# A change to a kernel

A Trainium2 kernel in raw Bass. Each change is traced through the code before it is run; then its result is given, and at the end why.

## The inputs

From the reference program:

~~~python
D_MODEL = 1024
BATCH = 1
SEQ = 256
DEPTH = 2
CHUNK = 64
Q_BLOCK = 128
ROPE_THETA = 500000.0
HEAD_DIM = 64
MLA_HEADS = 8
DIFF_HEADS = 4
FOX_HEADS = 4
D_MIX = (MLA_HEADS + DIFF_HEADS + FOX_HEADS) * HEAD_DIM
MLA_Q_RANK = 384
MLA_KV_RANK = 256
MLA_NOPE = 64
MLA_ROPE = 32
MLA_V = HEAD_DIM
DIFF_QK = HEAD_DIM // 2
DIFF_V = HEAD_DIM
DIFF_ROT = DIFF_QK // 4
DIFF_W = DIFF_HEADS * HEAD_DIM
FOX_W = FOX_HEADS * HEAD_DIM
IN_SPLITS = (MLA_Q_RANK, MLA_KV_RANK, MLA_ROPE,
             DIFF_W, DIFF_W, DIFF_W,
             FOX_W, FOX_W, FOX_W, FOX_HEADS)
IN_COLS = MLA_Q_RANK + MLA_KV_RANK + MLA_ROPE + 3 * DIFF_W + 3 * FOX_W + FOX_HEADS
N_EXPERTS = 16
N_GROUPS = 4
GROUP_SIZE = N_EXPERTS // N_GROUPS
TOP_K = 2
D_EXPERT = 512
DEEPNORM_ALPHA = (2 * DEPTH) ** 0.25
DEEPNORM_BETA = (8 * DEPTH) ** -0.25
LN_EPS = 1e-5
RMS_EPS = 1e-6
NEG_INF = -1e30
F32 = jnp.float32
D_FF = 2816
FFN_RESIDUAL = 0.5
SSD_HEADS = 16
SSD_HEAD_DIM = 64
SSD_GROUPS = 2
WINDOW = 128
def setup_inputs(seed=0):
    out = dict(first_inputs(seed))
    for name, value in second_inputs(seed + 1).items():
        if name != "x":
            out[name + "_2"] = value
    return out
def setup_inputs(seed=0):
    import zlib
    import numpy as np
    out = dict(_drawn_inputs(seed))
    spreads = {}
    factors = {'mla_q_norm_g': 8.0,
     'mla_kv_norm_g': 3.213,
     'diff_lam_k1': 3.323,
     'diff_subln_g': 2.715,
     'mem_norm_2': 7.332,
     'mem_knorm_2': 8.0,
     'ssd_conv_b_2': 3.858,
     'attn_bqkv_2': 4.569,
     'attn_qnorm_2': 7.84,
     'attn_knorm_2': 8.0,
     'attn_sinks_2': 18.825,
     'attn_bo_2': 4.142,
     'xattn_norm_2': 8.0,
     'xattn_qnorm_2': 8.0}
    for name, (base, spread) in spreads.items():
        noise = np.random.default_rng([zlib.crc32(name.encode()), seed]).standard_normal(out[name].shape)
        drawn = base * np.exp(spread * noise) if base else spread * noise
        out[name] = jnp.asarray(drawn.astype(out[name].dtype))
    for name, factor in factors.items():
        out[name] = (out[name] * factor).astype(out[name].dtype)
    return out
~~~

## The kernel

This version passes the check below. Parts that the changes do not touch are left out, as marked.

~~~python
from collections import Counter, namedtuple
from contextlib import ExitStack
import math
import numpy as np
import concourse.bass as bass
from concourse import mybir
F32 = mybir.dt.float32
F32R = mybir.dt.float32r
I32 = mybir.dt.int32
ACT = mybir.ActivationFunctionType
ALU = mybir.AluOpType
AXX = mybir.AxisListType.X
D, T, DEPTH, HD = 1024, 256, 2, 64
# ... lines 14 to 37 left out
def mask_constants():
    k = np.arange(256)
    q1 = 128 + np.arange(128)
# ... lines 41 to 107 left out
    return sum(c for _, c in ROWS[stage])
def plan_moving(K, N, wide=512):
    out = []
    for n0 in range(0, N, wide):
# ... lines 112 to 117 left out
def pack_moving(W, wide=512):
    K, N = W.shape
# ... lines 120 to 259 left out
    def tick(self, *keys, sem=None, by=1):
        sem = sem or self.name
        self.n[sem] += by
        for key in keys:
            self.K.at[key] = Mark(sem, self.n[sem])
        return self.K.sem[sem], by
# ... lines 266 to 268 left out
    def need(self, *keys):
        out = []
        for key in keys:
            if key is None or self.dry:
                continue
            if isinstance(key, list):
                out += self.need(*key)
                continue
            sem, value = key if isinstance(key, Mark) else self.K.at[key]
            if value > self.seen.get(sem, 0):
                self.seen[sem] = value
                out.append((self.K.sem[sem], value))
        return out
# ... lines 282 to 294 left out
        after = Counter(c.n)
# ... lines 296 to 335 left out
def run(steps):
    for _ in steps:
        pass
# ... lines 339 to 367 left out
def even_odd(ap, w):
    return ap.rearrange("p (s b d) -> p b s d", b=2, d=w)
PAIRS = [(0, 1), (2, 3)]
class Kernel:
    def __init__(self, nc, ctx, d):
# ... lines 373 to 377 left out
        self.lo = [sb(f"lo{i}", CW, F32R) for i in range(NR)]
        self.thi = sb("thi", 8 * T, F32R)
        self.tlo = sb("tlo", 8 * T, F32R)
        self.ahi = sb("ahi", 4 * T, F32R)
# ... lines 382 to 388 stand in the diff
        self.maskr = sb("maskr", 640, F32R)
        self.identr = self.maskr[:, 0:128]
        self.st = sb("st", 288)
# ... lines 392 to 395 left out
        self.bank = [ctx.enter_context(nc.psum_tensor(f"bank{i}", [128, 512], F32)) for i in range(8)]
# ... lines 397 to 411 left out
        self.first = {}
# ... lines 413 to 424 left out
    def row(self, stage, name):
        a, b = row_at(stage, name)
        return self.rows[:, a:b]
    def x(self, tt):
        return self.X[:, tt * D:(tt + 1) * D]
# ... lines 430 to 444 left out
    def split_act(self, a, c, part=None):
# ... lines 446 to 450 left out
        for p, (x, y) in [*enumerate(((0, n // 2), (n // 2, n)))][slice(None) if part is None else slice(part, part + 1)]:
            for w in c.need(("ld", i, p), ("used", i - NR) if i >= NR else None):
                a.wait_ge(*w)
            a.activation(self.hi[i % NR][:, x:y], self.stage[(2 * i + p) % (2 * NS)][:, :y - x], ACT.Copy).then_inc(
                *c.tick(("hi", i, p), sem="hi"))
    def split_dve(self, v, c, part=None):
# ... lines 457 to 466 left out
                *c.tick(("lo", i, p), sem="lo"))
    def pieces(self, c, name, Kd, N, wide=512, part=slice(None)):
        kt = Kd // 128
        for n0, w, k0, n in plan_moving(Kd, N, wide)[part]:
# ... lines 471 to 473 left out
    def rounded(key):
        return tuple({"lo": "hi", "qlo": "qhi"}.get(x, x) for x in key)
    def moving_pe(self, t, c, S, name, Kd, N, ready, free, src=None, turned=False, pairs=PAIRS, wide=512, quarters=None,
# ... lines 477 to 482 left out
        for n0, w, k0, n in plan:
# ... lines 484 to 540 left out
    def pair_pe(self, t, c, S, name, f, bank, ready, free, turned=False):
        i = c.chunk(name)
        hi, lo = self.hi[i % NR], self.lo[i % NR]
# ... lines 544 to 564 left out
        hi, lo = self.hi[i % NR], self.lo[i % NR]
# ... lines 566 to 578 left out
    def turn_pe(self, t, c, S, tag, src, kts, ready, free, b0=4, strip=None):
        strip = strip or (lambda tt, k: src(tt)[:, k * 128:(k + 1) * 128])
        for n, k0 in enumerate(range(0, kts, 2)):
            kk = min(2, kts - k0)
            bank = self.bank[b0 + n % 4]
            for w in c.need(ready, free[n]):
                t.wait_ge(*w)
            for j in range(kk):
                for tt in range(2):
                    m = t.transpose(bank[:, j * T + tt * 128:j * T + tt * 128 + 128],
                                    strip(tt, k0 + j), self.ident)
            m.then_inc(*c.tick((S, tag, "tp", n)))
    def turn_act(self, a, c, S, tag, kts, scale=None, free=None, hi=None, b0=4, part=slice(None), wrap=4):
        hi = self.thi if hi is None else hi
        for n, k0 in [*enumerate(range(0, kts, 2))][part]:
            kk = min(2, kts - k0)
            bank = self.bank[b0 + n % wrap]
            for w in c.need((S, tag, "tp", n), free):
                a.wait_ge(*w)
            if scale is None:
                a.activation(hi[:, k0 * T:(k0 + kk) * T], bank[:, :kk * T], ACT.Copy).then_inc(
                    *c.tick((S, tag, "hi", n)))
            else:
                for j in range(kk):
                    a.activation(hi[:, (k0 + j) * T:(k0 + j + 1) * T], bank[:, j * T:(j + 1) * T], ACT.Copy,
                                 scale=self.vec(scale, k0 + j)).then_inc(*c.tick((S, tag, "hi", n)))
    def turn_dve(self, v, c, S, tag, kts, scale=None, free=None, hi=None, lo=None, b0=4, part=slice(None), wrap=4):
        hi = self.thi if hi is None else hi
        lo = self.tlo if lo is None else lo
        for n, k0 in [*enumerate(range(0, kts, 2))][part]:
            kk = min(2, kts - k0)
            bank = self.bank[b0 + n % wrap]
            for w in c.need((S, tag, "hi", n), free):
                v.wait_ge(*w)
            if scale is None:
                sl = slice(k0 * T, (k0 + kk) * T)
                v.tensor_tensor(lo[:, sl], bank[:, :kk * T], hi[:, sl].bitcast(F32), ALU.subtract).then_inc(
                    *c.tick((S, tag, "lo", n)))
            else:
                for j in range(kk):
                    sl = slice((k0 + j) * T, (k0 + j + 1) * T)
                    v.scalar_tensor_tensor(lo[:, sl], bank[:, j * T:(j + 1) * T], self.vec(scale, k0 + j),
                                           hi[:, sl].bitcast(F32), ALU.mult, ALU.subtract).then_inc(
                        *c.tick((S, tag, "lo", n)))
    @staticmethod
    def turned(S, tag, kts=8):
        return [(S, tag, "lo", n) for n in range((kts + 1) // 2)]
# ... lines 626 to 632 left out
        st = self.ln_st(tt)
# ... lines 634 to 639 left out
    def ln_pow(self, g, c, S, shift=False):
        for tt in range(2):
# ... lines 642 to 644 left out
            g.tensor_tensor(st[:, 15:16], st[:, 14:15], self.c("half")[:, :1], ALU.pow).then_inc(*c.tick((S, "rstd", tt)))
# ... lines 646 to 650 left out
        st = self.ln_st(0)
        v.tensor_scalar(st[:, 17:18], st[:, 12:13], -1.0, None, ALU.mult).then_inc(*c.tick((S, "mean")))
    def ln_scaled_act(self, a, c, S, src):
        st = self.ln_st(0)
# ... lines 655 to 657 left out
    def ln_scaled(self, v, c, S, src, tts=(0, 1)):
        for tt in tts:
# ... lines 660 to 671 left out
    def ln_turn_pe(self, t, c, S, tag, before, src, free, tts=(0, 1)):
        for tt in tts:
# ... lines 674 to 697 left out
        for tt in range(2):
            self.rms_act(a, c, S, ("n", tt), src[tt], 1, D, ready[tt], 64 + 8 * tt, junk)
    def rms_x_dve(self, v, c, S, src, out):
        for tt in range(2):
# ... lines 702 to 707 left out
        for tt in range(2):
# ... lines 709 to 717 left out
        for m, part in enumerate(self.blocks(n)):
# ... lines 719 to 724 left out
    def heads_act(self, a, c, S, tag, n, width, dst, banks, p0=0, free=None):
        for m, part in enumerate(self.blocks(n)):
            if m % 2 == 0:
# ... lines 728 to 730 left out
                a.activation(dst[p0:p0 + width, i0:i0 + len(part) * 128],
                             self.bank[banks[m % len(banks)]][0:width, :len(part) * 128], ACT.Copy).then_inc(
                    *c.tick((S, tag, "ev", m)))
    def heads_dve(self, v, c, S, tag, n, width, dst, banks, p0=0, free=None):
        for m, part in enumerate(self.blocks(n)):
# ... lines 736 to 742 left out
    def heads(self, S, tag, n):
        return [(S, tag, "ev", m) for m in range(len(self.blocks(n)))]
# ... lines 745 to 752 left out
    def strips_act(self, a, c, S, tag, dst, bank, free=None):
        for w in c.need((S, tag, "tp"), free):
            a.wait_ge(*w)
        a.activation(dst[:, 0:2 * T], self.bank[bank][:, :], ACT.Copy).then_inc(*c.tick((S, tag, "ev")))
    def strips_dve(self, v, c, S, tag, dst, bank, free=None):
        for w in c.need((S, tag, "tp"), free):
            v.wait_ge(*w)
        v.tensor_copy(dst[:, 0:2 * T], self.bank[bank][:, :]).then_inc(*c.tick((S, tag, "ev")))
# ... lines 761 to 770 left out
    def attention_pe(self, t, c, S, units, ready, free, sc, pt, lean=False, order=None):
        for u, p in order or self.parts(len(units)):
# ... lines 773 to 775 left out
            if p == 0:
# ... lines 777 to 780 left out
                for j in range(H if "scores" in unit else 0):
# ... lines 782 to 787 left out
                    if j % per == per - 1:
                        m.then_inc(*c.tick((S, "scores", u, j // per)))
                if "banked" in unit:
                    m.then_inc(*c.tick((S, "scores", u, 0), (S, "scores", u, 1)))
# ... lines 792 to 800 left out
            elif p == 4 and "turned" in unit:
                bank = self.bank[PAIRS[u % 2][0]]
                apart = unit.get("apart", 0)
# ... lines 804 to 831 left out
    def attention_dve(self, v, c, S, units, pt, st2=None, lean=False, order=None, sc=None):
        for u, p in order or self.parts(len(units)):
# ... lines 834 to 838 left out
            if p == 1:
                for i in range((H + per - 1) // per):
# ... lines 841 to 845 left out
                    if "scores" in unit:
                        for w in c.need(c.last):
                            v.wait_ge(*w)
                        v.tensor_scalar(b[:, hs], m[:, hs], -scale, None, ALU.mult).then_inc(*c.tick((S, "bias", u, i)))
                for w in c.need(c.last) if "banked" in unit else ():
                    v.wait_ge(*w)
                if "shift" in unit:
# ... lines 853 to 855 left out
                    v.tensor_tensor(b, unit["shift"], m, ALU.subtract).then_inc(*c.tick((S, "bias", u, 0), (S, "bias", u, 1)))
                elif "sink" in unit:
                    v.scalar_tensor_tensor(r3(m, H // 2), r3(m, H // 2), scale, unit["sink"], ALU.mult, ALU.max).then_inc(
# ... lines 859 to 861 left out
                    v.tensor_tensor(r3(x, H // 2), unit["sink"], r3(m, H // 2), ALU.subtract).then_inc(*c.tick())
                    v.tensor_scalar(b, m, -1.0, None, ALU.mult).then_inc(*c.tick((S, "bias", u, 0), (S, "bias", u, 1)))
                elif "banked" in unit:
                    v.tensor_scalar(b, m, -scale, None, ALU.mult).then_inc(*c.tick((S, "bias", u, 0), (S, "bias", u, 1)))
# ... lines 866 to 880 left out
            elif p == 4 and "turned" in unit:
# ... lines 882 to 886 left out
                v.tensor_copy(hi, bank).then_inc(*c.tick(self.rounded(done)))
# ... lines 888 to 890 left out
            elif "turned" in unit:
                pass
            elif p == 3:
                if "sink" in unit:
                    for w in c.need((S, "expx", u)):
                        v.wait_ge(*w)
                    v.tensor_tensor(s, s, x, ALU.add).then_inc(*c.tick())
                for w in c.need((S, "exp", u), c.last):
                    v.wait_ge(*w)
# ... lines 900 to 904 left out
                for n in range(1, H * nt // 4):
                    for w in c.need((S, "pT", u, n), (S, "o", u - 2) if u > 1 else None):
                        v.wait_ge(*w)
                    v.tensor_copy(pt[u % 2][:, n * 512:(n + 1) * 512], self.bank[4 + n][:, :]).then_inc(
# ... lines 909 to 931 left out
    def attention_act(self, a, c, S, units, sc, pt, order=None):
        for u, p in order or self.parts(len(units)):
# ... lines 934 to 938 left out
            if p == 2:
                if "sink" in unit:
                    for w in c.need((S, "bias", u, 0)):
                        a.wait_ge(*w)
                    a.activation(x, x, ACT.Exp).then_inc(*c.tick((S, "expx", u)))
                for j in range(H):
# ... lines 945 to 947 left out
                    a.activation(sc[u % 2][:, j * nk:(j + 1) * nk], ps, ACT.Exp, bias=b[:, j:j + 1], scale=scale,
                                 accum_out=s[:, j:j + 1]).then_inc(*c.tick((S, "exp", u), (S, "exp", u, 2 * j // H)))
            elif p == 3:
                for n in range(2 if "turned" in unit else 1):
                    for w in c.need((S, "pT", u, n), (S, "o", u - 2) if u > 1 else None):
                        a.wait_ge(*w)
                    a.activation(pt[u % 2][:, n * 512:(n + 1) * 512], self.bank[4 + n][:, :], ACT.Copy).then_inc(
                        *c.tick((S, "pt", u, n)))
            yield
    def gated_pe(self, t, c, S, name, plan, ready, turned, free4, free0, aside=None, quad=False):
# ... lines 958 to 994 left out
    def gated_act(self, a, c, S, name, plan, at, gate=False, aside=None, quad=False):
        sil, val = self.room(at, T, 4), self.room(at + 4 * T, T, 4)
        for kind, f in plan:
# ... lines 998 to 1001 left out
            for f in self.strips_then(f, quad):
# ... lines 1003 to 1010 left out
                a.activation(self.ahi[:, sl], val[f % 4], ACT.Copy).then_inc(*c.tick((S, "ahi", f)))
            if aside:
                aside(f)
    def gated_pool(self, g, c, S, plan, at, gate, aside=None):
# ... lines 1015 to 1022 left out
    def gated_dve(self, v, c, S, name, plan, at, gate=False, aside=None, quad=False):
# ... lines 1024 to 1047 left out
    def wide_pe(self, t, c, S, plan, at, ready, free, held, aside=None):
        _, val = self.wide_rooms(at)
        last = max(f for k, f in plan if k == "gu") // 2
# ... lines 1051 to 1116 left out
    def wide_act(self, a, c, S, plan, at, scaled=True, aside=None):
        sil, _ = self.wide_rooms(at)
        last = max(f for k, f in plan if k == "gu") // 2
# ... lines 1120 to 1141 left out
    def wide_dve(self, v, c, S, plan, at, scaled=True, aside=None):
        sil, val = self.wide_rooms(at)
        last = max(f for k, f in plan if k == "gu") // 2
# ... lines 1145 to 1170 left out
    def add_dve(self, v, c, S, name, pair_turn, bias=None, split=True):
        turn, n0, w, full = pair_turn
# ... lines 1173 to 1176 left out
        for tt in range(2):
# ... lines 1178 to 1187 left out
        for _ in self.pieces(c, name, D, D):
# ... lines 1189 to 1193 left out
        for tt in range(2):
# ... lines 1195 to 1212 left out
        for tt in range(2):
# ... lines 1214 to 1222 left out
        for tt in range(2):
# ... lines 1224 to 1244 left out
        for tt in range(2):
# ... lines 1246 to 1249 left out
        for _ in range(5):
# ... lines 1251 to 1258 left out
        for tt in range(2):
# ... lines 1260 to 1276 left out
        R = {"proj": proj, "q": self.room(q_at, 768, 2),
             "v": self.room(q_at + 3072, 512, 2), "att": self.room(at, 1024, 4),
             "qT": self.room(at + 4096, 8 * T), "kT": self.room(at + 6144, 8 * T),
             "fqT": self.room(at + 8192, 2 * T), "fkT": self.room(at + 9216, 2 * T), "y": self.room(at + 8192, D, 2)}
# ... lines 1281 to 1289 left out
    def mixer_units(self, l, S):
        R = self.mixer_rooms()
        qT, kT, fqT, fkT, lb = (R[n] for n in ("qT", "kT", "fqT", "fkT", "lb"))
        col = lambda tt, i: self.col(R["proj"], tt, i)
        cum = [self.st[:, 8:12], self.st[:, 12:16]]
        def unit(tt, heads, out, m, kT_, qT_, place, **kw):
            nk = 128 * (tt + 1)
            two = 2 if "lam" in kw else 1
            h0, ng = heads[0] // two, len(heads) // two
# ... lines 1299 to 1325 left out
            def scores(t, out, h, last):
                return score(t, out, h, last)
# ... lines 1328 to 1330 left out
        def vals(src, h0, two=1):
            return lambda j, k: src(k)[:, (h0 + j // two) * 64:(h0 + j // two + 1) * 64]
        units = []
        for tt, hs in ((0, range(8)), (1, range(4)), (1, range(4, 8))):
# ... lines 1335 to 1338 left out
        for tt in (0, 1):
# ... lines 1340 to 1343 left out
        for tt, hs in ((0, range(8)), (1, range(4)), (1, range(4, 8))):
# ... lines 1345 to 1356 left out
        for tt in range(2):
            self.rms_act(a, c, S, ("dn", tt), o[tt], 4, 64, (S, "o", 2), 80 + 8 * tt, self.gb_[:, 1088:1152])
    def diff_means_dve(self, v, c, S):
        for tt in range(2):
            self.rms_dve(v, c, S, ("dn", tt), 4, 64, 1e-6, 80 + 8 * tt)
    def diff_pow(self, g, c, S):
        for tt in range(2):
# ... lines 1364 to 1366 left out
        for tt in range(2):
# ... lines 1368 to 1377 left out
        hi, lo = self.hi[i % NR], self.lo[i % NR]
# ... lines 1379 to 1391 left out
    def mixer_pe(self, t, c, l):
        S, (before, ln, src) = f"mix{l}", self.before_mixer(l)
        R = self.mixer_rooms()
# ... lines 1395 to 1397 left out
        ev = lambda name, turn: [(S, name, "ev", turn, tt) for tt in range(2)]
# ... lines 1399 to 1402 left out
        for i, _ in enumerate(self.moving_pe(t, c, S, wi_a, D, 1024, x, [(None, None)] * 2, turned=True, quarters=512)):
# ... lines 1404 to 1408 left out
        two = [(6, 7)]
# ... lines 1410 to 1452 left out
        wo = self.moving_pe(t, c, S, wo_a, 512, D, self.turned(S, "oa", 4), [[(S, "o", 6)] * 2, [(S, "o", 7)] * 2], turned=True,
                            quarters=512)
# ... lines 1455 to 1457 left out
        for tt in range(2):
# ... lines 1459 to 1465 left out
        for tt in range(2):
# ... lines 1467 to 1469 left out
    def mixer_act(self, a, c, l):
        S, (before, ln, src) = f"mix{l}", self.before_mixer(l)
        R = self.mixer_rooms()
        proj, q, qT, kT = (R[n] for n in ("proj", "q", "qT", "kT"))
# ... lines 1474 to 1506 left out
        for i, _ in enumerate(proj_in(wi_a, 1024, 0)):
            if i == 0:
# ... lines 1509 to 1511 left out
                if l == 0:
                    att = R["att"][2]
# ... lines 1514 to 1583 left out
        for _ in self.pieces(c, wo_a, 512, D):
            self.split_act(a, c)
        y = R["y"]
        for half in range(2):
# ... lines 1588 to 1610 left out
        for tt in range(2):
# ... lines 1612 to 1641 left out
    def mixer_dve(self, v, c, l):
        S, (before, ln, src) = f"mix{l}", self.before_mixer(l)
        R = self.mixer_rooms()
        proj, q, vv, qT, kT, y = (R[n] for n in ("proj", "q", "v", "qT", "kT", "y"))
        col = lambda tt, i: self.col(proj, tt, i)
        row = lambda n: self.row("mla", n)
# ... lines 1648 to 1683 left out
        for i, _ in enumerate(proj_in(wi_a, 1024, 0)):
# ... lines 1685 to 1778 left out
            v.tensor_copy(vv[1], self.bank[7][:, :]).then_inc(*c.tick((S, ukv, "ev", 0, 1)))
# ... lines 1780 to 1798 left out
        for turn, n0, w, full in self.pieces(c, wo_a, 512, D):
# ... lines 1800 to 1815 left out
        S = f"mix{l}"
        R = self.mixer_rooms()
# ... lines 1818 to 1825 left out
        S, R = f"moe{l}", self.moe_rooms(l)
# ... lines 1827 to 1833 left out
        S, R = f"moe{l}", self.moe_rooms(l)
# ... lines 1835 to 1840 left out
        S, R = f"moe{l}", self.moe_rooms(l)
# ... lines 1842 to 1847 left out
        S, M = f"moe{l}", f"mix{l}"
# ... lines 1849 to 1858 left out
        S, R = f"moe{l}", self.moe_rooms(l)
# ... lines 1860 to 1867 left out
        S, R, M = f"moe{l}", self.moe_rooms(l), f"mix{l}"
# ... lines 1869 to 1877 left out
        R = {"es": self.room(0, 2048), "xT": self.room(2048, 8 * T), "mm": self.room(4096, D, 2)}
# ... lines 1879 to 1898 left out
        last = l == DEPTH - 1
# ... lines 1900 to 1903 left out
        S, R = f"moe{l}", self.moe_rooms(l)
# ... lines 1905 to 1916 left out
        S, R = f"moe{l}", self.moe_rooms(l)
# ... lines 1918 to 1920 left out
        for tt in range(2):
# ... lines 1922 to 1948 left out
        S, R = f"moe{l}", self.moe_rooms(l)
# ... lines 1950 to 1957 left out
    def moe_dve(self, v, c, l):
        S, R = f"moe{l}", self.moe_rooms(l)
# ... lines 1960 to 1979 left out
        for tt in range(2):
# ... lines 1981 to 1990 left out
        b4, pairs = r3(bi, 4), R["pairs"]
# ... lines 1992 to 2003 left out
        for tt in range(2):
# ... lines 2005 to 2056 left out
        for turn, n0, w, full in self.pieces(c, "mem_wkv", D, 2 * D, part=slice(2, None)):
# ... lines 2058 to 2070 left out
        S, R = f"moe{l}", self.moe_rooms(l)
# ... lines 2072 to 2199 left out
    def compact_pe(self, t, c, l):
# ... lines 2201 to 2232 left out
        for kind, f in plan_experts():
# ... lines 2234 to 2251 left out
            if kind == "d":
                first = None
                if at == 0:
                    first = [(V, "gc"), (V, "xlo", 5), (V, "xlo", 6), (V, "xlo", 7)] if g < 2 else \
# ... lines 2256 to 2571 left out
    def cross_pe(self, t, c, l):
        S, before, wq, wo = f"cross{l}", ("ssd", "swa")[l], f"xwq{l}", f"xwo{l}"
        q, qT, P, pt = self.cross_rooms()
        free = self.freed(before)
        self.raw_turn_pe(t, c, S, before, free[4:])
# ... lines 2577 to 2583 stand in the diff
                    for w in c.need((S, wq, "ev", n, tt), self.heads(S, ("h", n), 4)):
                        t.wait_ge(*w)
                    for d in range(2):
                        i = 2 * h + d
                        m = t.matmul(self.bank[PAIRS[n][tt]][:, h % 2 * 256:h % 2 * 256 + 256],
                                     qT[:, i * T + tt * 128:i * T + tt * 128 + 128], self.memk[:, i * T:(i + 1) * T],
                                     start=(d == 0), stop=(d == 1))
                m.then_inc(*c.tick((S, "scores", n, tt)))
# ... lines 2592 to 2597 left out
                                    P[tt][:, (4 * n + x) * 128:(4 * n + x + 1) * 128], self.ident)
                m.then_inc(*c.tick((S, "pT", n, tt)))
# ... lines 2600 to 2606 stand in the diff
                            m = t.matmul(self.bank[6 + h % 2][:, d * T + tt * 128:d * T + tt * 128 + 128],
                                         self.memv[k][:, h * 256 + d * 128:h * 256 + d * 128 + 128],
                                         pt[tt][:, (2 * h + k) * 128:(2 * h + k + 1) * 128], start=(k == 0), stop=(k == 1))
                    if tt:
                        m.then_inc(*c.tick((S, "o", "tp", h)))
        def out(turn, first):
# ... lines 2613 to 2621 stand in the diff
                    xs = slice(k * T + tt * 128, k * T + tt * 128 + 128)
                    ws = slice(j * 512, (j + 1) * 512)
                    t.matmul(bank[:, :], self.thi[:, xs], hi[:, ws], start=(k == 0), stop=False)
                    t.matmul(bank[:, :], self.thi[:, xs], lo[:, ws], start=False, stop=False)
                    m = t.matmul(bank[:, :], self.tlo[:, xs], hi[:, ws], start=False, stop=(k == 7))
                if tt == 0 and not first:
                    m.then_inc(*c.tick((S, wo, "mm", turn, 0)))
            m.then_inc(*c.tick(("used", i), *([] if first else [(S, wo, "mm", turn, 1)]), sem="used"))
        for i, _ in enumerate(self.moving_pe(t, c, S, wq, D, D, n_lo, [free[0:2], free[2:4]], turned=True, quarters=512)):
            if i == 4:
                heads(0)
            if i == 5:
# ... lines 2634 to 2647 stand in the diff
        q, qT, P, pt = self.cross_rooms()
        junk = self.room(2 * D, D)
        self.raw_turn_act(a, c, S, before, f"xattn_norm{l}", junk[:, 0:512])
        def norm(n):
            for tt in range(2):
                self.rms_act(a, c, S, ("q", n, tt), q[tt][:, n * 512:(n + 1) * 512], 2, 256, (S, wq, "ev", n, tt),
                             self.cross_at(n, tt), junk)
        def heads(n):
# ... lines 2656 to 2662 stand in the diff
                m, s, b = self.cross_st(tt)
                for h in (2 * n, 2 * n + 1):
                    at = self.cross_at(n, tt) + 2 + h % 2
                    for w in c.need((S, "bias", n, tt)):
                        a.wait_ge(*w)
                    a.activation(P[tt][:, h * 256:(h + 1) * 256], self.bank[PAIRS[n][tt]][:, h % 2 * 256:h % 2 * 256 + 256],
                                 ACT.Exp, bias=b[:, h:h + 1], scale=self.st[:, at:at + 1],
                                 accum_out=s[:, h:h + 1]).then_inc(*c.tick((S, "exp", n, tt)))
        def copied(n):
            for w in c.need((S, "pT", n, 0)):
                a.wait_ge(*w)
            a.activation(pt[0][:, n * 512:(n + 1) * 512], self.bank[4][:, :], ACT.Copy).then_inc(*c.tick((S, "pt", n, 0)))
        for i, (turn, n0, w, full) in enumerate(self.pieces(c, wq, D, D)):
            self.split_act(a, c)
            if full:
                for tt in range(2):
                    for x in c.need((S, wq, "mm", turn, tt), (S, ("n", tt), "r")):
                        a.wait_ge(*x)
                    a.activation(q[tt][:, n0:n0 + w], self.bank[PAIRS[turn % 2][tt]][:, :w], ACT.Copy,
                                 scale=self.rstd(tt)).then_inc(
                        *c.tick((S, wq, "ev", turn, tt)))
            if i == 1:
                norm(0)
# ... lines 2686 to 2696 stand in the diff
            self.split_act(a, c)
            if i == 0:
                self.turn_act(a, c, S, "o", 8, b0=6, part=slice(2, 4), wrap=2)
        c.end(S)
    def cross_dve(self, v, c, l):
        S, before, wq, wo = f"cross{l}", ("ssd", "swa")[l], f"xwq{l}", f"xwo{l}"
        q, qT, P, pt = self.cross_rooms()
# ... lines 2704 to 2706 left out
                self.rms_dve(v, c, S, ("q", n, tt), 2, 1, 256 * 1e-6, self.cross_at(n, tt))
        def heads(n):
# ... lines 2709 to 2715 stand in the diff
                m, s, b = self.cross_st(tt)
                at = self.cross_at(n, tt)
                for w in c.need((S, "scores", n, tt)):
                    v.wait_ge(*w)
                v.tensor_reduce(m[:, 2 * n:2 * n + 2], r3(self.bank[PAIRS[n][tt]][:, :], 256), AXX, ALU.max).then_inc(*c.tick())
                for w in c.need(c.last, (S, ("q", n, tt), "r")):
                    v.wait_ge(*w)
                v.scalar_tensor_tensor(b[:, 2 * n:2 * n + 2], m[:, 2 * n:2 * n + 2], -1.0, self.st[:, at + 2:at + 4],
                                       ALU.mult, ALU.mult).then_inc(*c.tick((S, "bias", n, tt)))
# ... lines 2725 to 2733 left out
        def copied(n):
            for w in c.need((S, "pT", n, 1)):
# ... lines 2736 to 2752 stand in the diff
            if i == 1:
                self.turn_dve(v, c, S, "o", 8, b0=6, part=slice(2, 4), wrap=2)
# ... lines 2755 to 2763 left out
    def swa_rooms(self):
        R = {"qkv": self.room(0, 1536, 2), "raw": self.room(3072, 1536), "junk": self.room(3072, 64),
             "att": self.room(6144, D, 4)}
        fixed = self.round_room(4608, 1536)
        R["fixed"], R["window"], R["aliq"], R["alik"] = fixed, fixed[:, 0:256], fixed[:, 256:512], fixed[:, 512:1536]
        at = 6144 + 4096
        R["n"] = at
# ... lines 2771 to 2777 stand in the diff
    def swa_units(self):
# ... lines 2779 to 2791 stand in the diff
                            p0 = 64 * (h % 2)
                            if x is R["aliq"]:
                                x0, y0 = h // 2 % 2 * 128, h // 4 * T + 256 - nk
                            else:
                                x0, y0 = h // 2 * T + tt * 128, h // 4 * T
                            m = t.matmul(banks[b][:, j * nk:(j + 1) * nk], x[p0:p0 + 64, x0:x0 + 128],
                                         y[p0:p0 + 64, y0:y0 + nk], start=False, stop=(x is R["ql"] and j == per - 1))
                return m
            return f
        units = []
# ... lines 2802 to 2820 stand in the diff
        return self.swa_rooms()["qkv"][tt][:, at:at + 64 * H], H, col + 32 * tt
# ... lines 2822 to 2828 stand in the diff
        two = [(6, 7)]
        self.raw_turn_pe(t, c, S, before, free[4:])
        n_lo = self.turned(S, "n")
        run(self.moving_pe(t, c, S, "wkv", D, 512, n_lo, [free[0:2]], turned=True))
        run(self.moving_pe(t, c, S, "wq1", D, 512, n_lo, [free[2:4]], pairs=[(2, 3)]))
# ... lines 2834 to 2838 left out
        self.turn_pe(t, c, S, "q0", lambda tt: qkv[tt][:, 512:1024], 4, qn("q0"), k)
        q0, q1, o1 = (self.turned(S, n, 4) for n in ("q0", "q1", "o1"))
        def side():
            yield from wq2
            yield
# ... lines 2844 to 2850 stand in the diff
        run(self.moving_pe(t, c, S, "wo_2", 512, D, self.turned(S, "o2", 4), [[(S, "o", 4)] * 2, [(S, "o", 5)] * 2],
                           R["o2"], turned=True))
        c.end(S)
    def swa_act(self, a, c):
        S, before = "swa", "ffn11"
        R = self.swa_rooms()
        att = R["att"]
# ... lines 2858 to 2871 left out
        a.activation(R["fixed"], R["raw"], ACT.Copy).then_inc(*c.tick((S, "fixed")))
# ... lines 2873 to 2879 left out
        def side():
# ... lines 2881 to 2883 left out
            squares("q1", "wq2")
            yield
            yield
# ... lines 2887 to 2896 stand in the diff
        c.end(S)
    def swa_dve(self, v, c):
        S, before = "swa", "ffn11"
        R = self.swa_rooms()
        qkv, att = R["qkv"], R["att"]
        bias = self.row("swa", "bqkv")
        self.raw_turn_dve(v, c, S, "mix_norm1")
        def dense_in(name, n0, pair, quarters=False):
            for turn, _, w, full in self.pieces(c, name, D, 512):
# ... lines 2906 to 2908 left out
                if full:
                    for tt in range(2):
                        for x in c.need((S, name, "mm", turn, tt), (S, "rows"), (S, ("n", tt), "r")):
                            v.wait_ge(*x)
# ... lines 2913 to 2922 stand in the diff
                    for y in c.need((S, name, "mm", turn, tt), c.last):
# ... lines 2924 to 2934 stand in the diff
                ss = self.st[:, col:col + H]
# ... lines 2936 to 2948 left out
        def doubled():
            for w in c.need((S, "rows"), (S, "fixed")):
                v.wait_ge(*w)
            v.tensor_tensor(R["gain"], self.row("swa", "qn"), self.row("swa", "kn"), ALU.mult).then_inc(*c.tick())
# ... lines 2953 to 2975 left out
        def side():
            yield from wq2
            means("q1")
            yield
            scaled("q1")
# ... lines 2981 to 2990 stand in the diff
        self.rms_x_pool(g, c, S)
        for n in ("k", "q0", "q1"):
# ... lines 2993 to 3139 left out
    def ssd_act(self, a, c):
# ... lines 3141 to 3144 left out
        def conv(f):
            for k in (2 * f, 2 * f + 1):
                for w in c.need((S, "taps", k)):
                    a.wait_ge(*w)
                a.activation(cv[:, k * T:(k + 1) * T], cv[:, k * T:(k + 1) * T], ACT.Silu,
                             bias=self.vec("conv_b", k)).then_inc(*c.tick((S, "conv", k)))
        for f in range(6):
# ... lines 3152 to 3155 left out
            a.activation(R["U"][:, 2 * f:2 * f + 2, 4:260], r3(self.bank[f % 4][:, :], T), ACT.Copy).then_inc(*c.tick())
# ... lines 3157 to 3161 left out
        for turn, n0, w, full in self.pieces(c, "ssd_z", D, D + 16, WZ):
# ... lines 3163 to 3165 left out
            if full:
                wz = min(w, D - n0)
                pair = PAIRS[(turn + 1) % 2]
                for tt in range(2):
                    for x in c.need((S, "ssd_z", "mm", turn, tt)):
                        a.wait_ge(*x)
                    if wz < w:
                        a.activation(R["dt"][tt], self.bank[pair[tt]][:, wz:w], ACT.Copy).then_inc(*c.tick((S, "dt")))
# ... lines 3174 to 3223 left out
        def core():
# ... lines 3225 to 3242 left out
            def decay(tt, hb):
                for w in c.need((S, "seg", "mm", tt, hb), (S, "acs"), (S, "ysum", "mm", 0, hb // 2) if tt else (S, "band", 3)):
                    a.wait_ge(*w)
                for j in range(4):
                    h = hb * 4 + j
                    a.activation(M[:, h * 128:(h + 1) * 128], self.bank[4 + hb][:, j * 128:(j + 1) * 128], ACT.Relu,
                                 bias=R["acs"][:, tt * 16 + h:tt * 16 + h + 1], scale=-1.0).then_inc(*c.tick((S, "seg", tt, hb)))
# ... lines 3250 to 3603 left out
~~~

## The check

Each version is built for the chip and then run in the instruction-level simulator with its race detector on. The run must end, and the outputs must be finite and agree with the reference within bounds. A version can fail by a data race, a semaphore race, a deadlock, NaN or inf, wrong values, a read of memory that it has not written, or a refusal by the build. The simulator fills memory that was never written with NaN and refuses most reads of bytes that still belong to an earlier tile.

## Change 1, to the kernel above

~~~diff
--- before.py
+++ after.py
@@ -382,7 +382,6 @@
         self.alo = sb("alo", 4 * T, F32R)
         self.X = sb("X", 2 * D)
         self.gb_ = sb("gb_", 2 * D)
-        self.gb_r = nc.alloc_sbuf_tensor_at("gb_r", [128, 2 * D], F32R, offset=nc.sbuf_base - 8 * D)
         self.rows = sb("rows", max(row_len(s) for s in ROWS))
         self.const = sb("const_sb", NCONST)
         self.vecs = sb("vecs_sb", NV)
@@ -2577,7 +2576,8 @@
         n_lo = self.turned(S, "n")
         def heads(n):
             self.heads_pe(t, c, S, ("h", n), lambda tt, i: q[tt][:, (4 * n + i) * 128:(4 * n + i + 1) * 128], 4, 128,
-                          [(S, wq, "ev", n, tt) for tt in range(2)], (4 + 2 * n, 5 + 2 * n), n_lo[2 * n:2 * n + 2])
+                          [(S, wq, "ev", n, tt) for tt in range(2)], ((4, 5), (0, 1))[n],
+                          [(S, "exp", 0, tt) for tt in range(2)] if n else n_lo[0:2])
         def scores(n):
             for tt in range(2):
                 for h in (2 * n, 2 * n + 1):
@@ -2600,7 +2600,7 @@
         def values(n):
             for tt in range(2):
                 for h in (2 * n, 2 * n + 1):
-                    for w in c.need((S, "pt", n, tt), self.turned(S, "o")[0:2] if n else self.heads(S, ("h", 1), 4)):
+                    for w in c.need((S, "pt", n, tt), self.turned(S, "o")[0:2] if n else n_lo[2:4]):
                         t.wait_ge(*w)
                     for d in range(2):
                         for k in range(2):
@@ -2613,9 +2613,11 @@
             i = c.chunk(wo)
             hi, lo = self.hi[i % NR], self.lo[i % NR]
             for w in c.need(("hi", i, 1), ("lo", i, 1), [(S, "exp", turn, tt) for tt in range(2)],
-                            self.turned(S, "o")[0:2] if first else self.turned(S, "o")):
+                            self.heads(S, ("h", 1), 4), self.turned(S, "o")[0:2] if first else self.turned(S, "o")):
                 t.wait_ge(*w)
             for tt in range(2):
+                if tt:
+                    yield
                 bank = self.bank[PAIRS[turn][tt]]
                 for j in range(4):
                     k = j if first else 4 + j
@@ -2634,14 +2636,16 @@
                 scores(0)
         turn(0)
         heads(1)
+        values(0)
         scores(1)
-        values(0)
+        first = out(0, True)
+        next(first)
         turn(1)
-        out(0, True)
+        run(first)
         values(1)
-        out(1, True)
-        out(0, False)
-        out(1, False)
+        run(out(1, True))
+        run(out(0, False))
+        run(out(1, False))
         c.end(S)
     def cross_act(self, a, c, l):
         S, before, wq, wo = f"cross{l}", ("ssd", "swa")[l], f"xwq{l}", f"xwo{l}"
@@ -2656,7 +2660,7 @@
             for w in c.need((S, ("h", n), "tp", 0)):
                 a.wait_ge(*w)
             for i in range(2):
-                a.activation(qT[:, (4 * n + i) * T:(4 * n + i + 1) * T], self.bank[4 + 2 * n][:, i * T:(i + 1) * T], ACT.Copy,
+                a.activation(qT[:, (4 * n + i) * T:(4 * n + i + 1) * T], self.bank[(4, 0)[n]][:, i * T:(i + 1) * T], ACT.Copy,
                              scale=self.vec(f"xqn{l}", i)).then_inc(*c.tick((S, ("h", n), "ev", 0)))
         def exponentials(n):
             for tt in range(2):
@@ -2686,11 +2690,11 @@
             if i == 2:
                 heads(0)
                 exponentials(0)
+        copied(0)
+        heads(1)
         norm(1)
-        heads(1)
-        copied(0)
+        self.turn_act(a, c, S, "o", 8, b0=6, part=slice(0, 2), wrap=2)
         exponentials(1)
-        self.turn_act(a, c, S, "o", 8, b0=6, part=slice(0, 2), wrap=2)
         copied(1)
         for i in range(4):
             c.chunk(wo)
@@ -2709,7 +2713,7 @@
             for w in c.need((S, ("h", n), "tp", 1)):
                 v.wait_ge(*w)
             for i in range(2):
-                v.tensor_scalar(qT[:, (4 * n + 2 + i) * T:(4 * n + 3 + i) * T], self.bank[5 + 2 * n][:, i * T:(i + 1) * T],
+                v.tensor_scalar(qT[:, (4 * n + 2 + i) * T:(4 * n + 3 + i) * T], self.bank[(5, 1)[n]][:, i * T:(i + 1) * T],
                                 self.vec(f"xqn{l}", i), None, ALU.mult).then_inc(*c.tick((S, ("h", n), "ev", 1)))
         def shares(n):
             for tt in range(2):
@@ -2736,17 +2740,18 @@
                 v.wait_ge(*w)
             v.tensor_copy(pt[1][:, n * 512:(n + 1) * 512], self.bank[5][:, :]).then_inc(*c.tick((S, "pt", n, 1)))
         for i, _ in enumerate(self.pieces(c, wq, D, D)):
+            if i == 2:
+                heads(0)
             self.split_dve(v, c)
             if i == 1:
                 norm(0)
             if i == 2:
-                heads(0)
                 shares(0)
+        copied(0)
+        heads(1)
         norm(1)
-        heads(1)
-        copied(0)
+        self.turn_dve(v, c, S, "o", 8, b0=6, part=slice(0, 2), wrap=2)
         shares(1)
-        self.turn_dve(v, c, S, "o", 8, b0=6, part=slice(0, 2), wrap=2)
         copied(1)
         for i, p in enumerate([(0, 0, 512, False), (1, 512, 512, False), (0, 0, 512, True), (1, 512, 512, True)]):
             c.chunk(wo)
@@ -2771,7 +2776,7 @@
         R["gain"] = self.room(3072, 64)
         R["kd"] = self.room(3136, 512, 2)
         R["qh"], R["ql"] = self.round_room(at, 8 * T), self.round_room(at + 8 * T, 8 * T)
-        R["o1"] = [self.gb_r[:, i * D:(i + 1) * D] for i in range(2)]
+        R["o"] = [self.gb_[:, 0:512], self.gb_[:, 512:D]]
         R["o2"] = self.thi[:, 4 * T:], self.tlo[:, 4 * T:]
         R["sq"] = {"k": R["att"][2:4], "q0": R["att"][0:2], "q1": [self.room(at + 16 * T, 512), self.room(3136, 512)]}
         return R
@@ -2779,13 +2784,15 @@
         S = "swa"
         R = self.swa_rooms()
         qkv = R["qkv"]
-        def scores(tt):
+        def scores(tt, q):
             nk = 128 * (tt + 1)
             per = 512 // nk
             def f(t, c, banks, heads):
                 for b in range(2):
                     t.matmul(banks[b][:, :], self.identr, bc(R["window"][:, 256 - nk:256], 1, per), start=True, stop=False)
                 for x, y in ((R["aliq"], R["alik"]), (R["qh"], self.ahi), (R["qh"], self.alo), (R["ql"], self.ahi)):
+                    for w in c.need([self.rounded(n) for n in q] if x is R["qh"] else q if x is R["ql"] else None):
+                        t.wait_ge(*w)
                     for j in range(per):
                         for b in range(2):
                             h = heads[b * per + j]
@@ -2802,19 +2809,19 @@
         for half in range(2):
             for tt, h0, n in ((0, 8 * half, 8), (1, 8 * half, 4), (1, 8 * half + 4, 4)):
                 units.append(dict(
-                    ready=[self.turned("swa", f"q{half}", 4), self.turned("swa", "k", 4), ("swa", "fixed")],
+                    ready=[self.turned("swa", "k", 4), ("swa", "fixed")],
                     tt=tt, heads=[*range(h0, h0 + n, 2), *range(h0 + 1, h0 + n, 2)], nk=128 * (tt + 1), nb=n * (tt + 1) // 4, dv=64, scale=0.125,
-                    banked=scores(tt), sink=even_odd(self.row("swa", "sink")[:, h0:h0 + n], 1)[:, :, :, 0],
-                    apart=n // 2, turned=(*R[f"o{half + 1}"], (h0 - 8 * half) // 2, tt * 128,
-                                          (S, f"o{half + 1}", "lo", (h0 - 8 * half) // 4)),
+                    banked=scores(tt, self.turned("swa", f"q{half}", 4)), sink=even_odd(self.row("swa", "sink")[:, h0:h0 + n], 1)[:, :, :, 0],
+                    **(dict(apart=n // 2, turned=(*R["o2"], h0 // 2 - 4, tt * 128, (S, "o2", "lo", h0 // 4 - 2))) if half else
+                       dict(out=even_odd(R["o"][tt][:, h0 * 64:(h0 + n) * 64], 64))),
                     v=lambda j, k, kv=[(h0 + 2 * (j % (n // 2)) + j // (n // 2)) // 4 for j in range(n)]:
                     qkv[k][:, 256 + kv[j] * 64:256 + kv[j] * 64 + 64]))
         return units
     SWA = {"k": (0, 4, 160), "q0": (512, 8, 96), "q1": (1024, 8, 0)}
     SWA_PLAN = [(0, 0), (0, 1), (1, 0), (0, 2), (1, 1), None, None, (0, 3), (1, 2), None, (0, 4), None, (2, 0), (2, 1), None,
                 (1, 3), (1, 4), (2, 2), None, (2, 3), None, (2, 4),
-                (3, 0), (3, 1), None, (4, 0), (3, 2), (4, 1), None, None, (3, 3), (4, 2), (3, 4), None,
-                (5, 0), (5, 1), (4, 3), None, (4, 4), None, (5, 2), None, (5, 3), None, (5, 4), None]
+                (3, 0), (3, 1), None, (4, 0), (3, 2), (4, 1), None, None, (3, 3), (4, 2), None, (3, 4), (4, 3),
+                (5, 0), (5, 1), None, None, (4, 4), (5, 2), None, None, (5, 3), None, (5, 4), None, None]
     SWA_ORDER, SWA_BESIDE = placed(SWA_PLAN)
     def strip(self, n, tt):
         at, H, col = self.SWA[n]
@@ -2822,7 +2829,7 @@
     def swa_pe(self, t, c):
         S, before = "swa", "ffn11"
         R = self.swa_rooms()
-        qkv, att, kd = R["qkv"], R["att"], R["kd"]
+        qkv, att, o, kd = R["qkv"], R["att"], R["o"], R["kd"]
         free = self.freed(before)
         ev = lambda name, turn: [(S, name, "ev", turn, tt) for tt in range(2)]
         qn = lambda n: [(S, "qn", n, tt) for tt in range(2)]
@@ -2844,7 +2851,12 @@
             yield
             self.turn_pe(t, c, S, "q1", lambda tt: qkv[tt][:, 1024:1536], 4, qn("q1"), ev("wq2", 0), b0=6)
             yield
-            yield from self.moving_pe(t, c, S, "wo_1", 512, D, o1, [q1], R["o1"], pairs=two, quarters=0)
+            self.turn_pe(t, c, S, "o1", lambda tt: o[tt], 4, [(S, "o", 1), (S, "o", 2)], q1, b0=6)
+            yield
+            for i, _ in enumerate(self.moving_pe(t, c, S, "wo_1", 512, D, o1, [o1], pairs=two, quarters=0)):
+                yield
+                if i == 3:
+                    yield
             yield
         mixed(self.attention_pe(t, c, S, self.swa_units(), None, [ev("wkv", 0), ev("wq1", 0), q0], att[0:2], att[2:4], lean=True,
                                 order=self.SWA_ORDER), side(), self.SWA_BESIDE)
@@ -2887,10 +2899,11 @@
             yield
             self.turn_act(a, c, S, "q1", 4, hi=R["qh"][:, 4 * T:], b0=6)
             yield
+            self.turn_act(a, c, S, "o1", 4, b0=6)
+            yield
             for _ in dense("wo_1", 512, D):
-                for _ in range(4):
+                for _ in range(5):
                     yield
-            yield
         mixed(self.attention_act(a, c, S, self.swa_units(), att[0:2], att[2:4], order=self.SWA_ORDER), side(),
               self.SWA_BESIDE)
         run(dense("wo_2", 512, D))
@@ -2913,10 +2926,10 @@
                         v.scalar_tensor_tensor(qkv[tt][:, n0:n0 + w], self.bank[pair[tt]][:, :w], self.rstd(tt),
                                                bias[:, n0:n0 + w], ALU.mult, ALU.add).then_inc(*c.tick((S, name, "ev", turn, tt)))
                 yield
-        def dense_out(name, pairs, bias, quarters=False):
+        def dense_out(name, pairs, quarters=False):
             for turn, n0, w, full in self.pieces(c, name, 512, D):
                 self.split_dve(v, c)
-                for _ in range(3 + turn if quarters else 0):
+                for _ in range(4 if quarters else 0):
                     yield
                 for tt in range(2):
                     x = self.x(tt)[:, n0:n0 + w]
@@ -2924,11 +2937,12 @@
                         v.wait_ge(*y)
                     v.tensor_tensor(x, x, self.bank[pairs[turn % len(pairs)][tt]][:, :w], ALU.add).then_inc(
                         *c.tick((S, name, "ev", turn, tt), (S, "x", tt), (S, "y", tt, turn)))
-                    if bias is not None:
-                        for y in c.need(c.last):
-                            v.wait_ge(*y)
-                        v.tensor_tensor(x, x, bias[:, n0:n0 + w], ALU.add).then_inc(*c.tick((S, "x", tt)))
                 yield
+        def biased():
+            for tt in range(2):
+                for y in c.need(c.last):
+                    v.wait_ge(*y)
+                v.tensor_tensor(self.x(tt), self.x(tt), self.row("swa", "bo"), ALU.add).then_inc(*c.tick((S, "x", tt)))
         def means(n):
             for tt in range(2):
                 x, H, col = self.strip(n, tt)
@@ -2981,10 +2995,13 @@
             yield
             self.turn_dve(v, c, S, "q1", 4, hi=R["qh"][:, 4 * T:], lo=R["ql"][:, 4 * T:], b0=6)
             yield
-            yield from dense_out("wo_1", [(6, 7)], self.row("swa", "bo"), quarters=True)
+            self.turn_dve(v, c, S, "o1", 4, b0=6)
+            yield
+            yield from dense_out("wo_1", [(6, 7)], quarters=True)
         mixed(self.attention_dve(v, c, S, self.swa_units(), att[2:4], lean=True, order=self.SWA_ORDER, sc=att[0:2]), side(),
               self.SWA_BESIDE)
-        run(dense_out("wo_2", PAIRS, None))
+        biased()
+        run(dense_out("wo_2", PAIRS))
         c.end(S)
     def swa_pool(self, g, c):
         S = "swa"
~~~

### Trace

1. Hunks in order.
 - `gb_r`, the F32R alias of `gb_`, goes.
 - `cross_pe.heads(1)` moves from banks 6,7 to 0,1 and is freed by `(S,"exp",0,tt)`.
 - `values(0)` waits for `n_lo[2:4]` instead of the evacuation of heads 1.
 - `out` waits for `heads(h,1)` and yields before tt=1. PE order becomes turn(0), heads(1), values(0), scores(1), half of out(0,True), turn(1), the rest, values(1).
 - `cross_act`/`cross_dve`: heads 1 read banks 0/1; copied(0) and heads(1) come before norm(1); the "o" turns come before exponentials(1)/shares(1). DVE heads(0) moves ahead of `split_dve` at i=2.
 - `swa`: `R["o"]` is two F32 strips of `gb_`; scores wait for q per term; half-0 units use `out=`; the plan changes; a new "o1" turn goes through banks 6,7 into `thi/tlo[:, :4T]`; `wo_1` reads the default source; yields are recounted; `biased()` adds `bo` after the mixed section.

2. Cross, banks 0,1. Scores(0) writes `PAIRS[0]` = (0,1). DVE reads both for the maximum; ACT reads them in `exponentials(0)` after `(S,"bias",0,tt)`, which follows the reduce. Does heads(1) overwrite live scores? Its free list has two entries, exp 0,0 and exp 0,1, the same form as the `n_lo` pair it replaces, and block m goes to bank m. Each exp key is the later tick of its two heads. Closed by the exp keys.

3. Next writer of banks 0,1 is `out(0,True)`. It now waits for `self.heads(S, ("h", 1), 4)`, so the ACT read of bank 0 and the DVE read of bank 1 are finished. `out(1,True)` uses banks 2,3 and waits for exp 1. Between the two halves of `first`, PE runs turn(1) in banks 4,5, which leaves the open sum in bank 0 untouched. `start=(k == 0)` and `stop=(k == 7)` still bracket one group per bank.

4. Banks 6,7. values(0) is first there after the input turn, whose groups n=2,3 are banks 6,7, and waits for `n_lo[2:4]`. values(1) waits for `turned("o")[0:2]`. Both close. `thi[0:4T]` is overwritten by the "o" turn after `(S,"o","tp",n)`. Those ticks follow every wq matmul on PE, and the Trainium skill (TensorE: Matmul & The Clock Gate) says matmuls complete in program order. No race there.

5. Deadlock in cross, dependency by dependency. PE turn(0) needs shares(0); heads(1) needs exp 0; values(0) needs copied(0) on ACT and DVE. ACT runs copied(0), heads(1), norm(1), turn o. DVE runs copied(0), heads(1), norm(1), turn o, shares(1). norm(1) needs the evacuated q on ACT, and ACT's sums of squares on DVE. PE scores(1) needs heads(1) evacuated, which both engines do early. This closes.

6. `next(first)` waits for `("hi", i, 1)` and `("lo", i, 1)` of wo chunk 0 before PE issues turn(1). ACT issues copied(1), which needs turn(1), before the printed `c.chunk(wo)` / `split_act`. If `split_act` splits exactly the current chunk, this is a cycle. If it splits a chunk ahead, chunk 0 of wo is split in the last wq trip. The line that sets `i` in `split_act` is left out.

7. The same question arises in DVE at i=2: heads(0) waits for a transpose that PE issues at its step i=4, possibly inside chunk 2, before `split_dve` at trip 2. With a one-chunk lead, chunk 2 was split at trip 1 and the wait is met. Without it there would be a second cycle. Both new orders make sense only with a lead: an out placed before turn(1) fills PE time only when its weights are already split. The printed lines fix neither reading, so this stays the main risk and is not a finding.

8. SWA scores. `ready` loses q, and `scores(tt, q)` waits inside: `rounded` turns `(swa,"q0","lo",n)` into the hi keys for `x is R["qh"]`, and the lo keys are waited for at `R["ql"]`. The window and alibi terms read only `fixed` and, for the window, `self.identr`. `qh` with `ahi`/`alo` needs q hi and k, and k remains in `ready`. `R` is a single dictionary in the closure, so the `is` tests hold. Closed.

9. Half-0 units: H=8, nt=1 or H=4, nt=2, so two pT groups. ACT copies `range(1)`, DVE copies `range(1, 2)`: banks 4 and 5 are each copied once. DVE p==3 has a sink branch for units that are not turned (`s, s, x, ALU.add` after expx). Does the `out` view with four dimensions fit the DVE writer? That line is left out. The sink branch outside the turned path shows that path was meant for sink units.

10. Statistics now live until p==4 for units 0 to 2. Plan: (0,4) precedes (2,0); (1,4) precedes (3,1); (2,4) precedes (4,1). No slot of parity u%2 is rewritten early. Units 3 to 5 each appear with parts 0 to 4, and for unit 5, (5,0) follows (3,4).

11. Side counts. The old plan has 16 `None`, the new one 18. The old wo_1 part took 9 yields; now the o1 turn takes 1 and wo_1 takes 10. PE: 8 quarters, one extra at i=3, one trailing = 10. ACT: 2×5 = 10. DVE: 2×(4+1) = 10. The seventh `None` sits before (2,4) and holds the q1 turn; the eighth follows (3,1) and holds the o1 turn, after all of units 0 to 2 is written. DVE evacuates wo_1 turn 0 in segment 5; PE ends its matmuls in segment 4 and reuses banks 6,7 in segment 6. No cycle.

12. New o1 turn. `turn_pe` reads `o[tt]` after `(S,"o",1)` and `(S,"o",2)`; unit 0 is earlier on DVE and covered by the same count. Banks 6,7 are free by `q1`, both lo keys. Output goes to `thi/tlo[:, 0:4T]`, whose readers (wkv, wq1, wq2) precede the transpose on PE; `o2` uses the upper half. `wo_1` has ready `o1` and free `[o1]`, one key for each of banks 6 and 7. Both transpose operands are F32, and `gb_[:, 0:1024]` lies inside what the old o1 covered.

13. `biased()` waits for `c.last` before each 1024-wide add, after both wo_1 evacuations; `(S,"rows")` was waited for before. `wo_2` then waits for `c.last` again. The Trainium skill (VectorE: DVE Perf Modes) warns that same-engine read after write needs a semaphore, and these waits supply it. The sum is unchanged.

14. Weighing: banks, keys, buffers and yield counts close. The riskiest new access is PE reuse of banks 0,1 for heads(1) and then out(0,True), closed by the exp keys and by `self.heads(S, ("h", 1), 4)`. What remains is the hidden lead of the splits, which would give a deadlock if absent, and the hidden `out` writer. The forecast is that the version passes.

Verdict before the run: it passes the check (chance of passing: 75 in 100).

### Result

The version failed with a data race.

~~~text
RaceCondition: Single-core race (core 0)
READ(st) without proper synchronization with prior op WRITE(st) which is Activation instruction #1493, but this READ is only synchronized with Activation instructions through #1492.
Prior Instruction I-34359 : ACT Activation out=[dt.float32@scr_set+6144:[[19240, 128], [1, 256]], dt.float32@st_set+112:[[288, 128], [1, 1]]] in=[dt.float32@bank0_set:[[512, 128], [1, 256]], dt.float32@st_set+144:[[288, 128], [1, 1]], 0.125, 0] func=ActivationFunctionType.Exp  update:S[s_act]++1
Current Instruction I-29106 : DVE TensorTensor wait:S[s_act]>=848 out=[dt.float32@st_set+112:[[288, 128], [1, 4]]] in=[dt.float32@st_set+112:[[288, 128], [1, 4]], dt.float32@st_set+128:[[288, 128], [1, 4]]] op=AluOpType.add  update:S[s_dve]++1
~~~

## Trying a fix

The DVE add over `st` columns 112 to 115 waits for `s_act` at 848, which covers ACT instructions through #1492. ACT #1493 is an `Exp` whose `accum_out` writes column 112. Four columns, 256 keys and output in `att[0]` mark unit 2. In `attention_act`, part 2 ticks `expx` first and then writes each `s[:, j:j + 1]`. In part 3 the DVE sink branch waits only for `(S, "expx", u)` before `s, s, x, ALU.add`; its wait for `(S, "exp", u)` comes after the add. The new `out=` in half-0 sink units brings them into this branch. Step 9 trusted it. The add needs the last accumulator write. `(S, "exp", u)` is ticked later on the same semaphore than `expx`, so waiting for it covers both inputs, for units 0 to 2 alike.

~~~diff
--- before.py
+++ after.py
@@ -892,5 +892,5 @@
             elif p == 3:
                 if "sink" in unit:
-                    for w in c.need((S, "expx", u)):
+                    for w in c.need((S, "exp", u)):
                         v.wait_ge(*w)
                     v.tensor_tensor(s, s, x, ALU.add).then_inc(*c.tick())
~~~

The add now starts after the last `accum_out` of its unit, and the `expx` write is counted by the same value. No cycle is added, because the next DVE wait already asked for `(S, "exp", u)`. The remaining risk lies behind this fault: the left-out writer of `out`, the banks of units that are not turned beside `wo_1`, and the recounted side steps. Those counts close in print, so passing is likely. Chance of passing: 83 in 100.

The patched version passed the check.

The run confirms that the race is gone and that no other fault which the check detects was hidden behind it; the patched version was not run on a chip. The patch cures the fault and gives up no part of the change. The wait for `exp` only moves ahead of the add that needs it, and the later request for the same key remains. The worries about the `out` writer and the side steps are not borne out.

## Why change 1 failed

Engines synchronise only through semaphores, as the Trainium skill's page "Trainium Architecture — The Big Picture" states. A wait on one input therefore does not order a later write to the other. Before the change each swa unit carried `turned`, so `elif "turned" in unit: pass` was taken ahead of `elif p == 3`, and the short wait never ran for swa. A chip could add to stale sums, or lose the sink term when ACT writes afterwards.

The trace in hindsight. Step 9 visited the place. It named the branch "(`s, s, x, ALU.add` after expx)" and then asked only whether the four-dimensional `out` view fits. It took the branch as "meant for sink units" and never asked who writes `s`. The printed `attention_act` and the next DVE wait, `c.need((S, "exp", u), c.last)`, made the gap readable before the run.

Step 14's statement that keys and buffers close is therefore false. The deadlock suspicion of steps 6 and 7 is not borne out: the patched version keeps that cross order and completes in the simulator. The counts in step 11 (16 and 18 `None`, 9 and 10 yields) recount correctly.

To carry over. When a change drops or adds a unit's key so that a shared helper takes another branch, check each operand of every instruction in that branch against its last writer, on whichever engine that writer runs. A wait on one of two inputs does not cover the other when that one is written later.
